# A change to a kernel

A Trainium2 kernel in Tile. Each change is traced through the code before it is run; then its result is given, and at the end why.

## The inputs

From the reference program:

~~~python
D_MODEL = 1024
BATCH = 1
SEQ = 512
DEPTH = 2
HEAD_DIM = 64
N_HEADS_MOBA = 4
N_HEADS_FOX = 4
N_HEADS_MLA = 4
N_HEADS_DIL = 4
W_MOBA = N_HEADS_MOBA * HEAD_DIM
W_FOX = N_HEADS_FOX * HEAD_DIM
W_DIL = N_HEADS_DIL * HEAD_DIM
MOBA_BLOCK = 256
MOBA_TOPK = 3
MOBA_Q_CHUNK = 64
Q_BLOCK = 128
MLA_Q_RANK = 192
MLA_KV_RANK = 128
MLA_NOPE_DIM = 64
MLA_ROPE_DIM = 32
MLA_V_DIM = 64
MLA_Q_UP = N_HEADS_MLA * (MLA_NOPE_DIM + MLA_ROPE_DIM)
MLA_KV_UP = N_HEADS_MLA * (MLA_NOPE_DIM + MLA_V_DIM)
W_MLA = N_HEADS_MLA * MLA_V_DIM
DILATED_CONFIGS = ((128, 1), (512, 4), (2048, 16))
ROPE_THETA = 10000.0
RMS_EPS = 1e-6
D_FF = -(-8 * D_MODEL // (3 * 256)) * 256
IN_SIZES = (3 * W_MOBA, 3 * W_FOX, N_HEADS_FOX, MLA_Q_RANK, MLA_KV_RANK, MLA_ROPE_DIM, 3 * W_DIL)
D_IN = 3 * W_MOBA + 3 * W_FOX + N_HEADS_FOX + MLA_Q_RANK + MLA_KV_RANK + MLA_ROPE_DIM + 3 * W_DIL
MIX_WIDTH = W_MOBA + W_FOX + W_MLA + W_DIL
kernel_name = "hybrid_parallel_heads_decoder"
def setup_inputs(seed: int = 0) -> dict:
    key = jax.random.key(seed)
    ks = jax.random.split(key, 16)
    f32 = jnp.float32
    def nrm(k, shape, fan_in):
        return jax.random.normal(k, shape, f32) * (fan_in ** -0.5)
    def gain(k, dim):
        return 1.0 + 0.02 * jax.random.normal(k, (DEPTH, dim), f32)
    x = jax.random.normal(ks[0], (BATCH, SEQ, D_MODEL), f32)
    positions = jnp.broadcast_to(jnp.arange(SEQ, dtype=jnp.int32)[None, :], (BATCH, SEQ))
    return {
        "x": x,
        "positions": positions,
        "w_in": nrm(ks[1], (DEPTH, D_MODEL, D_IN), D_MODEL),
        "b_forget": 0.1 * jax.random.normal(ks[2], (DEPTH, N_HEADS_FOX), f32),
        "g_mla_q": gain(ks[3], MLA_Q_RANK),
        "w_mla_q_up": nrm(ks[4], (DEPTH, MLA_Q_RANK, MLA_Q_UP), MLA_Q_RANK),
        "g_mla_kv": gain(ks[5], MLA_KV_RANK),
        "w_mla_kv_up": nrm(ks[6], (DEPTH, MLA_KV_RANK, MLA_KV_UP), MLA_KV_RANK),
        "w_out": nrm(ks[7], (DEPTH, MIX_WIDTH, D_MODEL), MIX_WIDTH),
        "g_pre_mix": gain(ks[8], D_MODEL),
        "g_post_mix": gain(ks[9], D_MODEL),
        "w_gate": nrm(ks[10], (DEPTH, D_MODEL, D_FF), D_MODEL),
        "w_up": nrm(ks[11], (DEPTH, D_MODEL, D_FF), D_MODEL),
        "w_down": nrm(ks[12], (DEPTH, D_FF, D_MODEL), D_FF),
        "g_pre_ffn": gain(ks[13], D_MODEL),
        "g_post_ffn": gain(ks[14], D_MODEL),
    }
def setup_inputs(seed=0):
    import zlib
    import numpy as np
    out = dict(_drawn_inputs(seed))
    spreads = {}
    factors = {'g_mla_q': 8.0, 'g_mla_kv': 7.451, 'g_post_ffn': 3.47, 'b_forget': 6.057}
    for name, (base, spread) in spreads.items():
        noise = np.random.default_rng([zlib.crc32(name.encode()), seed]).standard_normal(out[name].shape)
        drawn = base * np.exp(spread * noise) if base else spread * noise
        out[name] = __import__('jax').numpy.asarray(drawn.astype(out[name].dtype))
    for name, factor in factors.items():
        out[name] = (out[name] * factor).astype(out[name].dtype)
    return out
~~~

## The kernel

This version passes the check below.

~~~python
import math
import numpy as np
import concourse.bass as bass
import concourse.tile as tile
from concourse import mybir
from concourse._compat import with_exitstack
F32 = mybir.dt.float32
F32R = mybir.dt.float32r
I32 = mybir.dt.int32
AF = mybir.ActivationFunctionType
ALU = mybir.AluOpType
PSUM = bass.MemoryType.PSUM
P = 128
S = 512
NT = S // P
D = 1024
KD = D // P
FF = 2816
KF = FF // P
EPS = 1e-6
NEG = -1e30
C_MOBA, C_FOX, C_LAT, C_DIL = 0, 768, 1536, 1892
N_LAT = 356
NR, NTMP, NPART, WRAW, WSPL = 12, 5, 3, 5, 6
PRW = P * NT * (NT + 1) // 2
SHARE_MIX, SHARE_HEADS, SHARE_FFN = 4, 10, 2
L_CQ, L_CKV, L_KR = 4, 196, 324
K_ID, K_TRI, K_CAUSAL, K_DIL, K_SGN, K_FQ, K_FR = 0, 128, 256, 768, 1280, 1281, 1282
K_SEL = K_FR + 16
K_ROW = K_SEL + 4
K_ALL = K_ROW + 4
def _constants():
    c = np.zeros((P, K_ALL), np.float32)
    p = np.arange(P)
    c[:, K_ID:K_ID + P] = np.eye(P)
    c[:, K_TRI:K_TRI + P] = p[:, None] <= p[None, :]
    d = p[:, None] - np.arange(S)[None, :] + (S - P)
    c[:, K_CAUSAL:K_CAUSAL + S] = np.where(d >= 0, 0.0, NEG)
    m = (d <= 128).astype(int) + (d % 4 == 0) + (d % 16 == 0)
    c[:, K_DIL:K_DIL + S] = np.where((d >= 0) & (m > 0), np.log(np.maximum(m, 1)), NEG)
    c[:, K_SGN] = np.where(p % 64 < 32, -1.0, 1.0)
    c[:, K_FQ] = (10000.0 ** (-(p % 32) / 32.0)).astype(np.float32)
    c[:, K_FR:K_FR + 16] = (10000.0 ** (-np.arange(16) / 16.0)).astype(np.float32)
    r = np.arange(16)
    for o in (0, 32):
        c[o + r, K_SEL + r % 4] = 1.0
        c[o + r, K_ROW + r // 4] = -1.0
    return c
def _two_pi_parts():
    parts, rest = [], 2.0 * math.pi
    for _ in range(3):
        e = math.floor(math.log2(rest)) - 7
        v = math.floor(rest / 2.0 ** e) * 2.0 ** e
        parts.append(v)
        rest -= v
    parts.append(float(np.float32(rest)))
    return parts
def f32(ap):
    return ap.bitcast(F32)
@with_exitstack
def decoder(ctx, tc, x, positions, w_in, b_forget, g_mla_q, w_mla_q_up, g_mla_kv, w_mla_kv_up,
            w_out, g_pre_mix, g_post_mix, w_gate, w_up, w_down, g_pre_ffn, g_post_ffn, consts, out):
    nc = tc.nc
    depth = w_in.shape[0]
    keep = ctx.enter_context(tc.tile_pool(name="keep", bufs=1))
    wp = ctx.enter_context(tc.tile_pool(name="wp", bufs=1))
    small = ctx.enter_context(tc.tile_pool(name="small", bufs=8))
    ps_mm = ctx.enter_context(tc.tile_pool(name="ps_mm", bufs=3, space=PSUM))
    ps_s = ctx.enter_context(tc.tile_pool(name="ps_s", bufs=2, space=PSUM))
    ps_t = ctx.enter_context(tc.tile_pool(name="ps_t", bufs=2, space=PSUM))
    ps_o = ctx.enter_context(tc.tile_pool(name="ps_o", bufs=1, space=PSUM))
    def bank(pool, name):
        return pool.tile([P, 512], F32, name=name, tag=pool.name)
    scratch = ctx.enter_context(tc.tile_pool(name="scratch", bufs=1, space=bass.MemoryType.DRAM))
    x_mid = [scratch.tile([S, D], F32, name=f"x_mid{l}") for l in range(depth - 1)]
    def R(dt, name):
        return keep.tile([P, 512], dt, name=name, tag="ring", bufs=NR)
    def T(dt, name):
        return keep.tile([P, 512], dt, name=name, tag="temp", bufs=NTMP)
    def H(name):
        return keep.tile([P, 512], F32, name=name, tag="part", bufs=NPART)
    def slot(tag, dt, name):
        n = 6 if tag == "E" else 4
        return keep.tile([P, n, 512], dt, name=name, tag="slot" + tag)[:, 0:4, :]
    def load_x(l, t):
        xt = [R(F32, "xt") for _ in range(2)]
        src = x[0] if l == 0 else x_mid[l - 1]
        for c in range(2):
            nc.sync.dma_start(xt[c], src[t * P:(t + 1) * P, 512 * c:512 * c + 512])
        return xt
    cst = keep.tile([P, K_ALL], F32, name="cst")
    x0 = load_x(0, 0)
    nc.scalar.dma_start(cst[:, K_ID:K_TRI], consts[:, K_ID:K_TRI])
    ident = cst[:, K_ID:K_ID + P]
    tri = cst[:, K_TRI:K_TRI + P]
    ones = keep.tile([P, P], F32, name="ones")
    nc.vector.memset(ones, 1.0)
    warm = small.tile([P, 1], F32, name="warm", tag="warm", bufs=1)
    nc.scalar.activation(warm, ones[:, 0:1], AF.Square)
    mhalf = keep.tile([P, 2], F32, name="mhalf")
    nc.vector.memset(mhalf, -0.5)
    cosT = keep.tile([P, S], F32, name="cosT")
    sinT = keep.tile([P, S], F32, name="sinT")
    cosN = keep.tile([P, NT, 16], F32, name="cosN")
    sinN = keep.tile([P, NT, 16], F32, name="sinN")
    ptb = [keep.tile([P, 512], F32R, name=f"ptb{i}") for i in range(2)]
    for z in ptb:
        nc.vector.memset(f32(z[:, 0:P]), 0.0)
    cpad = keep.tile([P, P], F32, name="cpad")
    nc.gpsimd.memset(cpad, 0.0)
    sel = keep.tile([P, 4], F32R, name="sel")
    def gain(src, l, queue=nc.scalar):
        g = [R(F32, "gain") for _ in range(2)]
        for c in range(2):
            queue.dma_start(g[c], src[l:l + 1, 512 * c:512 * c + 512].broadcast_to([P, 512]))
        return g
    chunk_no = [0]
    pool_share = [SHARE_MIX]
    def weights(src, shape, into=None):
        raw = wp.tile([P] + shape, F32, name="wraw", tag="wraw", bufs=WRAW)
        if into is None:
            hi = wp.tile([P] + shape, F32R, name="whi", tag="whi", bufs=WSPL)
            lo = wp.tile([P] + shape, F32R, name="wlo", tag="wlo", bufs=WSPL)
        else:
            hi, lo = into
        nc.sync.dma_start(raw, src)
        nc.scalar.copy(hi, raw)
        chunk_no[0] += 1
        if pool_share[0] and chunk_no[0] % pool_share[0] == 0:
            nc.gpsimd.tensor_tensor(lo, raw, f32(hi), op=ALU.subtract)
        else:
            nc.vector.tensor_tensor(lo, raw, f32(hi), op=ALU.subtract)
        return hi, lo
    def weights_twice(src, shape):
        raw = wp.tile([P] + shape, F32, name="wraw", tag="wraw", bufs=WRAW)
        hi = wp.tile([P] + shape, F32R, name="whi", tag="whi", bufs=WSPL)
        lo = wp.tile([P] + shape, F32R, name="wlo", tag="wlo", bufs=WSPL)
        for i in range(2):
            nc.sync.dma_start(raw[64 * i:64 * i + 64], src)
        nc.scalar.copy(hi, raw)
        nc.vector.tensor_tensor(lo[0:64], raw[0:64], f32(hi[0:64]), op=ALU.subtract)
        return hi, lo
    def w_cols(l, c0, n, k0, kn):
        return w_in[l, k0 * P:(k0 + kn) * P, c0:c0 + n].rearrange("(k p) c -> p k c", p=P)
    def weights_v(l, c0, i):
        return weights(w_cols(l, c0, 256, 2 * i, 2), [2, 256])
    last_mm = [None]
    def mm3(ps, a_hi, a_lo, b_hi, b_lo, start, stop):
        nc.tensor.matmul(ps, a_hi, b_hi, start=start, stop=False)
        nc.tensor.matmul(ps, a_hi, b_lo, start=False, stop=False)
        last_mm[0] = nc.tensor.matmul(ps, a_lo, b_hi, start=False, stop=stop)
    def pre_norm(t, xt, g, h):
        hn, r = norm_stats(xt)
        norm_scale(xt, g, hn, r)
        return norm_turn(t, norm_transpose(hn), h)
    def norm_stats(xt):
        ss = small.tile([P, 2], F32, name="ss", tag="ss")
        hn = [T(F32, "hn") for _ in range(2)]
        for j in range(2):
            square_mean(hn[j], xt[j], ss[:, j:j + 1])
        return hn, row_rstd(ss)
    def norm_scale(xt, g, hn, r):
        for j in range(2):
            nc.vector.scalar_tensor_tensor(hn[j], xt[j], r, g[j], op0=ALU.mult, op1=ALU.mult)
        return hn
    def norm_transpose(hn):
        pts = []
        for j in range(2):
            pt = bank(ps_t, "hnT")
            for k in range(4):
                nc.tensor.transpose(pt[:, k * P:(k + 1) * P], hn[j][:, k * P:(k + 1) * P], ident)
            pts.append(pt)
        return pts
    def norm_turn(t, pts, h):
        for j in range(2):
            v = pts[j].rearrange("p (k t) -> p k t", k=4)
            hi, lo = [h[i][j][:, :, t * P:(t + 1) * P] for i in range(2)]
            last = nc.scalar.copy(hi, v), nc.vector.tensor_tensor(lo, v, f32(hi), op=ALU.subtract)
        return last
    def square_mean(junk, src, ss):
        nc.scalar.activation(junk, src, AF.Square, scale=D ** -0.5, accum_out=ss)
    def row_rstd(ss):
        r = small.tile([P, 1], F32, name="rstd", tag="rstd")
        nc.gpsimd.tensor_scalar(r, ss[:, 0:1], ss[:, 1:2], EPS, op0=ALU.add, op1=ALU.add)
        nc.gpsimd.tensor_tensor(r, r, mhalf[:, 0:1], op=ALU.pow)
        return r
    def rope_tables():
        pos = T(F32, "pos")
        posn = small.tile([P, NT], F32, name="posn", tag="posn", bufs=1)
        posi = T(I32, "posi")
        posni = small.tile([P, NT], I32, name="posni", tag="posni", bufs=1)
        nc.scalar.dma_start(posi, positions[0:1, :].broadcast_to([P, S]))
        nc.scalar.dma_start(posni, positions.rearrange("o (t p) -> p (o t)", p=P))
        nc.vector.tensor_copy(pos, posi)
        nc.vector.tensor_copy(posn, posni)
        nc.vector.tensor_scalar(pos, pos, cst[:, K_FQ:K_FQ + 1], None, op0=ALU.mult)
        angn = small.tile([P, NT * 16], F32, name="angn", tag="angn", bufs=1)
        for t in range(NT):
            nc.vector.tensor_scalar(angn[:, 16 * t:16 * (t + 1)], cst[:, K_FR:K_FR + 16], posn[:, t:t + 1], None, op0=ALU.mult)
        kn = small.tile([P, NT * 16], F32, name="kn", tag="kn", bufs=1)
        magic = 1.5 * 2.0 ** 23
        pi = 3.1415925
        for ang, k, ct, st in ((angn, kn, cosN.rearrange("p t j -> p (t j)"), sinN.rearrange("p t j -> p (t j)")),
                               (pos, f32(posi), cosT, sinT)):
            nc.vector.tensor_scalar(k, ang, 1.0 / (2.0 * math.pi), magic, op0=ALU.mult, op1=ALU.add)
            nc.vector.tensor_scalar(k, k, magic, None, op0=ALU.subtract)
            for c in _two_pi_parts():
                nc.vector.scalar_tensor_tensor(ang, k, -c, ang, op0=ALU.mult, op1=ALU.add)
            nc.vector.tensor_scalar(ang, ang, pi, -pi, op0=ALU.min, op1=ALU.max)
            nc.vector.tensor_scalar(k, ang, -1.0, None, op0=ALU.mult)
            nc.vector.tensor_tensor(k, k, ang, op=ALU.max)
            nc.vector.tensor_scalar(k, k, -1.0, math.pi / 2.0, op0=ALU.mult, op1=ALU.add)
            nc.scalar.activation(ct, k, AF.Sin)
            nc.scalar.activation(st, ang, AF.Sin)
        nc.vector.tensor_scalar(sinT, sinT, cst[:, K_SGN:K_SGN + 1], None, op0=ALU.mult)
    def mixing(l, h_in, in_slots, out_slots, w_first):
        def hh(k, ts=slice(0, S)):
            return h_in[0][k // 4][:, k % 4, ts]
        def hl(k, ts=slice(0, S)):
            return h_in[1][k // 4][:, k % 4, ts]
        mix = {}
        def proj_v(c0, tag):
            w = []
            vt = new_v(tag)
            def fetch():
                w.extend(w_first if w_first and c0 == C_FOX + 512 else [weights_v(l, c0, i) for i in range(4)])
            def step(t):
                ps = bank(ps_mm, "ps_v")
                ts = slice(t * P, (t + 1) * P)
                for k in range(KD):
                    hi, lo = w[k // 2]
                    mm3(ps[:, 0:256], hh(k, ts), hl(k, ts), hi[:, k % 2, :], lo[:, k % 2, :], k == 0, k == KD - 1)
                    yield 0.33
                put_v(vt, t, ps[:, 0:256].rearrange("p (a b d) -> p a b d", a=2, b=2))
            return vt, [(None if t else fetch, lambda t=t: step(t), 2.6) for t in range(NT)]
        def new_v(tag):
            return slot(tag, F32R, "v").rearrange("p t (c d) -> p t c d", d=64)
        def put_v(vt, t, src):
            v = vt[:, t].rearrange("p (a c) d -> p a c d", a=2)
            hi, lo = v[:, :, 0:4:3, :], v[:, :, 1:3, :]
            nc.scalar.copy(hi, src)
            nc.vector.tensor_tensor(lo, src, f32(hi), op=ALU.subtract)
        def fetch_T(c0):
            return [weights(w_cols(l, c0, P, 4 * i, 4), [4, P]) for i in range(2)]
        def proj_T(w):
            ps = bank(ps_mm, "ps_qk")
            for i in range(2):
                hi, lo = w[i]
                for j in range(4):
                    k = 4 * i + j
                    mm3(ps, hi[:, j, :], lo[:, j, :], hh(k), hl(k), k == 0, k == KD - 1)
                    yield 0.65
            return ps
        def rope(ps, scale):
            a = T(F32, "rope_a")
            b = T(F32, "rope_b")
            nc.scalar.mul(a, ps, scale)
            for i in range(4):
                o = i ^ 1
                nc.sync.dma_start(b[32 * o:32 * o + 32, :], a[32 * i:32 * i + 32, :])
            nc.vector.tensor_tensor(a, a, cosT, op=ALU.mult)
            nc.gpsimd.tensor_tensor(b, b, sinT, op=ALU.mult)
            nc.vector.tensor_tensor(a, a, b, op=ALU.add)
            return a
        def q_pair(src, scale):
            r = []
            for i in range(2):
                q = R(F32R, "q_stk")
                own, oth = slice(64 * i, 64 * i + 64), slice(64 - 64 * i, 128 - 64 * i)
                nc.scalar.mul(q[own], src[own], scale)
                nc.vector.scalar_tensor_tensor(q[oth], src[own], scale, f32(q[own]), op0=ALU.mult, op1=ALU.subtract)
                r.append(q)
            return r
        def k_pair(src):
            r = []
            kl = R(F32R, "kl_stk")
            for i in range(2):
                kh = R(F32R, "kh_stk")
                own, oth = slice(64 * i, 64 * i + 64), slice(64 - 64 * i, 128 - 64 * i)
                nc.scalar.copy(kh[own], src[own])
                nc.scalar.copy(kh[oth], src[own])
                nc.vector.tensor_tensor(kl[own], src[own], f32(kh[own]), op=ALU.subtract)
                r.append((kh, kl[own]))
            return r
        def proj_qk(c0, rotary):
            passes = {}
            q = {}
            w = {}
            def fetch(j):
                w[j] = fetch_T(c0 + P * (2 * (j % 2) + j // 2))
            def step_q(i):
                ps = yield from proj_T(w[2 * i])
                q[i] = q_pair(rope(ps, 0.125), 1.0) if rotary else q_pair(ps, 0.125)
            def step_k(i):
                ps = yield from proj_T(w[2 * i + 1])
                for j, (kh, kl) in enumerate(k_pair(rope(ps, 1.0) if rotary else ps)):
                    passes[2 * i + j] = [(q[i][j], kh), (q[i][j][64 * j:64 * j + 64], kl)]
            return passes, [(lambda j=j: fetch(j), lambda j=j: (step_k if j % 2 else step_q)(j // 2), 5.2) for j in range(4)]
        units_done = [0]
        half_mix = {}
        fox_add = {}
        def attention(e0, tag, passes, vt, bias, spans, outer, more=None):
            units = [(h, sp) for sp in spans for h in range(4)] if outer else [(h, sp) for h in range(4) for sp in spans]
            return [(attend(e0, tag, h, sp[0], sp[1], passes, vt, bias, more), sum(sp) * (sp[1] - sp[0]) + sp[1], lambda h=h: h in passes)
                    for h, sp in units]
        def run(steps):
            for fetch, go, _ in steps:
                if fetch:
                    fetch()
                for _ in go():
                    pass
        def weave(parts):
            steps = [st for _, fill in parts for st in fill]
            def stream():
                for fetch, go, _ in steps:
                    if fetch:
                        fetch()
                    yield from go()
            work = stream()
            owed = [0.0]
            def spend(cost):
                owed[0] += cost
                while owed[0] > 0:
                    got = next(work, None)
                    if got is None:
                        owed[0] = 0.0
                        return
                    owed[0] -= got
            plan = []
            for units, fill in parts:
                rate = sum(f[2] for f in fill) / sum(u[1] for u in units)
                plan += [(gen, rate * weight, ready) for gen, weight, ready in units]
            def begin(i):
                while not plan[i][2]():
                    owed[0] -= next(work)
                next(plan[i][0])
            begin(0)
            for i, (gen, cost, _) in enumerate(plan):
                if i + 1 < len(plan):
                    begin(i + 1)
                for _ in gen:
                    spend(cost / 2)
            spend(1e9)
        def attend(e0, tag, h, qa, qb, passes, vt, bias, more):
            neg = small.tile([P, NT], F32, name="neg", tag="neg", bufs=3)
            e = e0 + h // 2
            nq = qb - qa
            den = small.tile([P, nq], F32, name="den", tag="den", bufs=4)
            pr = keep.tile([P, PRW], F32, name="pr", tag="pr", bufs=2)
            offs = {}
            off = 0
            for qt in range(qa, qb):
                nk = (qt + 1) * P
                ps = bank(ps_s, "ps_s")
                w = max(256, nk)
                terms = passes[h] + ([more[h]] if more else [])
                n = len(terms)
                for i, (a, b) in enumerate(terms):
                    nc.tensor.matmul(ps[:, 0:w], a if a.shape[-1] == P else a[:, qt * P:(qt + 1) * P], b[:, 0:w],
                                     start=i == 0, stop=i == n - 1)
                p = pr[:, off:off + nk]
                nc.vector.tensor_tensor_reduce(p, ps[:, 0:nk], bias(h, qt, p), scale=-1.0, scalar=3e38,
                                               op0=ALU.add, op1=ALU.min, accum_out=neg[:, qt:qt + 1])
                nc.scalar.activation(p, p, AF.Exp, bias=neg[:, qt:qt + 1], scale=-1.0, accum_out=den[:, qt - qa:qt - qa + 1])
                offs[qt] = off
                off += nk
            nc.vector.reciprocal(den, den)
            for qt in range(qa, qb):
                p = pr[:, offs[qt]:offs[qt] + (qt + 1) * P]
                nc.gpsimd.tensor_scalar(p, p, den[:, qt - qa:qt - qa + 1], 1.0, op0=ALU.mult, op1=ALU.mult)
            yield
            ncol = (qb - qa) * P
            po = bank(ps_o, "ps_o")
            ops = {}
            def turn(blocks, hi, lo):
                pt = bank(ps_t, "pT")
                for i, (kt, qt) in enumerate(blocks):
                    nc.tensor.transpose(pt[:, i * P:(i + 1) * P], pr[:, offs[qt] + kt * P:offs[qt] + (kt + 1) * P], ident)
                n = len(blocks) * P
                nc.scalar.copy(hi, pt[:, 0:n])
                nc.vector.tensor_tensor(lo, pt[:, 0:n], f32(hi), op=ALU.subtract)
            def weigh(kt):
                mh, ml, o = ops[kt]
                v = vt[:, kt, 2 * h:2 * h + 2, :].rearrange("p a d -> p (a d)")
                nc.tensor.matmul(o, v, mh, start=kt == 0, stop=False)
                nc.tensor.matmul(o, v, ml, start=False, stop=kt == qb - 1)
            def turn_last():
                hi, lo = ptb
                turn([(qb - 1, qb - 1), (qb - 2, qb - 2), (qb - 2, qb - 1)], hi[:, P:512], lo[:, P:512])
                o = po[:, ncol - 256:ncol]
                ops[qb - 1] = (hi[:, 0:256], lo[:, 0:256], o)
                ops[qb - 2] = (hi[:, 256:512], lo[:, 256:512], o)
            units_done[0] += 1
            bufs = [[pta[:, 2 * j + i, :] for i in range(2)] for j in range(2)]
            if nq == 4:
                for kt in (0, 1):
                    n = (4 - kt) * P
                    hi, lo = [z[:, 0:n] for z in bufs[kt]]
                    turn([(kt, qt) for qt in range(kt, 4)], hi, lo)
                    ops[kt] = (hi, lo, po[:, kt * P:512])
            elif qa > 0:
                hi, lo = bufs[units_done[0] % 2]
                turn([(kt, qt) for kt in (0, 1) for qt in (qa, qa + 1)], hi, lo)
                for kt in (0, 1):
                    ops[kt] = (hi[:, 256 * kt:256 * kt + 256], lo[:, 256 * kt:256 * kt + 256], po[:, 0:ncol])
            if nq == 2:
                turn_last()
            yield
            if nq == 4:
                turn_last()
            if qb > 2:
                weigh(0)
                weigh(1)
                yield
            for kt in range(qb - 2, qb):
                weigh(kt)
            cols = slice(qa * P, qb * P)
            own, oth = slice(64 * (h % 2), 64 * (h % 2) + 64), slice(64 - 64 * (h % 2), 128 - 64 * (h % 2))
            if h % 2 == 0:
                half_mix[e, qa] = (H("mixf"), H("mixt"))
            mf, mt = half_mix[e, qa]
            nc.scalar.copy(mt[own, 0:ncol], po[oth, 0:ncol])
            nc.vector.tensor_tensor(mf[own, 0:ncol], po[own, 0:ncol], mt[own, 0:ncol], op=ALU.add)
            if h % 2 == 1:
                if e0 not in mix:
                    m = slot(tag, F32R, "mix")
                    for i in range(2):
                        mix[e0 + i] = (m[:, 2 * i, :], m[:, 2 * i + 1, :])
                mh, ml = mix[e]
                nc.scalar.copy(mh[:, cols], mf[:, 0:ncol])
                nc.gpsimd.tensor_tensor(ml[:, cols], mf[:, 0:ncol], f32(mh[:, cols]), op=ALU.subtract)
        def window(col):
            return lambda h, qt, tmp: cst[:, col + (NT - 1 - qt) * P:col + S]
        vt_fox, steps = proj_v(C_FOX + 512, out_slots[0])
        latq = slot(out_slots[3], F32, "lat")
        lat = [latq[:, t, :] for t in range(NT)]
        steps[0][0]()
        lat_hi = keep.tile([P, KD, N_LAT], F32R, name="lat_hi", tag="slotE")
        lat_lo = [slot(s, F32R, "lat_lo") for s in out_slots[1:3]]
        wl = [weights(w_in[l, k * P:(k + 1) * P, C_LAT:C_LAT + N_LAT], [N_LAT],
                      into=(lat_hi[:, k, :], lat_lo[k // 4][:, k % 4, 0:N_LAT])) for k in range(KD)]
        for t in range(NT):
            for _ in steps[t][1]():
                pass
            ps = bank(ps_mm, "ps_lat")
            ts = slice(t * P, (t + 1) * P)
            for k in range(KD):
                mm3(ps[:, 0:N_LAT], hh(k, ts), hl(k, ts), *wl[k], k == 0, k == KD - 1)
            nc.scalar.copy(lat[t][:, 0:N_LAT], ps[:, 0:N_LAT])
        fox_passes, fox_qk = proj_qk(C_FOX, False)
        run(fox_qk[:1])
        if l == 0:
            with tc.issue_after(normed[0].ins):
                nc.scalar.dma_start(cst[:, K_TRI:], consts[:, K_TRI:])
            nc.vector.tensor_copy(sel, cst[:, K_SEL:K_SEL + 4])
        bf = small.tile([P, 4], F32, name="bf", tag="bf", bufs=1)
        nc.sync.dma_start(bf, b_forget[l:l + 1, :].broadcast_to([P, 4]))
        fg = small.tile([P, NT, 4], F32, name="fg", tag="fg", bufs=1)
        ab = small.tile([P, NT, 4], F32, name="ab", tag="fab", bufs=1)
        ex = small.tile([P, NT, 4], F32, name="ex", tag="fex", bufs=1)
        up = small.tile([P, NT, 4], F32, name="up", tag="fup", bufs=1)
        for t in range(NT):
            nc.vector.tensor_tensor(fg[:, t, :], lat[t][:, 0:4], bf, op=ALU.add)
        nc.vector.tensor_scalar(ab, fg, -1.0, None, op0=ALU.mult)
        nc.vector.tensor_tensor(ab, ab, fg, op=ALU.min)
        nc.scalar.activation(ex, ab, AF.Exp)
        nc.vector.tensor_scalar(up, ex, 1.0, None, op0=ALU.add)
        nc.vector.tensor_scalar(ab, up, -1.0, None, op0=ALU.add)
        nc.vector.tensor_tensor(ex, ex, ab, op=ALU.subtract)
        nc.scalar.activation(ab, up, AF.Ln)
        nc.vector.reciprocal(up, up)
        nc.vector.tensor_tensor(ex, ex, up, op=ALU.mult)
        nc.vector.tensor_tensor(ab, ab, ex, op=ALU.add)
        nc.vector.tensor_scalar(fg, fg, 0.0, None, op0=ALU.min)
        nc.vector.tensor_tensor(fg, fg, ab, op=ALU.subtract)
        if l == 0:
            with tc.issue_after(normed[0].ins), tc.issue_after(normed[1].ins):
                rope_tables()
        gq = keep.tile([P, 192], F32, name="gq", tag="gq", bufs=1)
        gkv = keep.tile([P, P], F32, name="gkv", tag="gkv", bufs=1)
        nc.sync.dma_start(gq, g_mla_q[l:l + 1, :].broadcast_to([P, 192]))
        nc.sync.dma_start(gkv, g_mla_kv[l:l + 1, :].broadcast_to([P, P]))
        jk = T(F32, "jk")
        pq0, pq1 = bank(ps_t, "cq0T"), bank(ps_t, "cq1T")
        pkv = bank(ps_s, "ckvT")
        for t in range(NT):
            ss = small.tile([P, 2], F32, name="ss2", tag="ss2")
            zq, zkv = lat[t][:, L_CQ:L_CKV], lat[t][:, L_CKV:L_KR]
            nc.scalar.activation(jk[:, 0:192], zq, AF.Square, accum_out=ss[:, 0:1])
            nc.scalar.activation(jk[:, 192:320], zkv, AF.Square, accum_out=ss[:, 1:2])
            r = small.tile([P, 2], F32, name="r2", tag="r2")
            nc.gpsimd.tensor_scalar(r[:, 0:1], ss[:, 0:1], 1.0 / 192, EPS, op0=ALU.mult, op1=ALU.add)
            nc.gpsimd.tensor_scalar(r[:, 1:2], ss[:, 1:2], 1.0 / 128, EPS, op0=ALU.mult, op1=ALU.add)
            nc.gpsimd.tensor_tensor(r, r, mhalf, op=ALU.pow)
            nc.vector.scalar_tensor_tensor(zq, zq, r[:, 0:1], gq, op0=ALU.mult, op1=ALU.mult)
            nc.vector.scalar_tensor_tensor(zkv, zkv, r[:, 1:2], gkv, op0=ALU.mult, op1=ALU.mult)
            ts = slice(t * P, (t + 1) * P)
            nc.tensor.transpose(pq0[:, ts], lat[t][:, L_CQ:L_CQ + P], ident)
            nc.tensor.transpose(pq1[0:64, ts], lat[t][:, L_CQ + P:L_CKV], ident)
            nc.tensor.transpose(pkv[:, ts], zkv, ident)
        def split(src, rows=P):
            hi, lo = R(F32R, "sp_hi"), R(F32R, "sp_lo")
            nc.scalar.copy(hi[0:rows], src)
            nc.vector.tensor_tensor(lo[0:rows], src, f32(hi[0:rows]), op=ALU.subtract)
            return hi[0:rows], lo[0:rows]
        q0, kvT = split(pq0), split(pkv)
        q1 = R(F32R, "q1_stk")
        nc.scalar.copy(q1[0:64], pq1[0:64])
        nc.vector.tensor_tensor(q1[64:128], pq1[0:64], f32(q1[0:64]), op=ALU.subtract)
        run(fox_qk[1:2])
        wq0 = weights(w_mla_q_up[l, 0:P, :], [384])
        wq1 = weights_twice(w_mla_q_up[l, P:192, :], [384])
        wkv = weights(w_mla_kv_up[l], [512])
        nat = keep.tile([P, 8, 4, 96], F32, name="nat", tag="slotE")
        qn = [nat[:, t] for t in range(NT)]
        kn = [nat[:, NT + t] for t in range(NT)]
        vt_mla = new_v(out_slots[1])
        def rope_nat(x1, x2, c, s, o1, o2, t1):
            nc.vector.tensor_tensor(o1, x1, c, op=ALU.mult)
            nc.vector.tensor_tensor(t1, x2, s, op=ALU.mult)
            nc.vector.tensor_tensor(o1, o1, t1, op=ALU.subtract)
            nc.vector.tensor_tensor(o2, x2, c, op=ALU.mult)
            nc.vector.tensor_tensor(t1, x1, s, op=ALU.mult)
            nc.vector.tensor_tensor(o2, o2, t1, op=ALU.add)
        rk = small.tile([P, NT, 32], F32, name="rk", tag="rk", bufs=1)
        t4 = small.tile([P, NT, 16], F32, name="t4", tag="t4", bufs=1)
        kr = latq[:, :, L_KR:N_LAT]
        rope_nat(kr[:, :, 0:16], kr[:, :, 16:32], cosN, sinN, rk[:, :, 0:16], rk[:, :, 16:32], t4)
        for t in range(NT):
            ts = slice(t * P, (t + 1) * P)
            ps = bank(ps_mm, "ps_qup")
            mm3(ps[:, 0:384], q0[0][:, ts], q0[1][:, ts], wq0[0], wq0[1], True, False)
            nc.tensor.matmul(ps[:, 0:384], q1[:, ts], wq1[0], start=False, stop=False)
            nc.tensor.matmul(ps[:, 0:384], q1[0:64, ts], wq1[1][0:64], start=False, stop=True)
            qr = small.tile([P, 4, 32], F32, name="qr", tag="qr", bufs=2)
            t1 = small.tile([P, 4, 16], F32, name="t1", tag="t1", bufs=2)
            pv = ps[:, 0:384].rearrange("p (h d) -> p h d", h=4)
            nc.scalar.mul(qn[t][:, :, 0:64], pv[:, :, 0:64], 96.0 ** -0.5)
            nc.scalar.mul(qr, pv[:, :, 64:96], 96.0 ** -0.5)
            rope_nat(qr[:, :, 0:16], qr[:, :, 16:32], cosN[:, t, None, :].to_broadcast([P, 4, 16]),
                     sinN[:, t, None, :].to_broadcast([P, 4, 16]), qn[t][:, :, 64:80], qn[t][:, :, 80:96], t1)
            ps = bank(ps_mm, "ps_kvup")
            mm3(ps, kvT[0][:, ts], kvT[1][:, ts], wkv[0], wkv[1], True, True)
            kv = ps.rearrange("p (h c d) -> p h c d", h=4, c=2)
            nc.scalar.copy(kn[t][:, :, 0:64], kv[:, :, 0, :])
            put_v(vt_mla, t, ps.rearrange("p (a b c d) -> p a b c d", a=2, b=2, c=2)[:, :, :, 1, :])
            nc.vector.tensor_copy(kn[t][:, :, 64:96], rk[:, t, None, :].to_broadcast([P, 4, 32]))
        pta = slot(out_slots[3], F32R, "pta")
        mla_passes = {}
        def mla_head(h):
            qk = []
            for src in (qn, kn):
                pt = bank(ps_t, "natT")
                for t in range(NT):
                    nc.tensor.transpose(pt[0:96, t * P:(t + 1) * P], src[t][:, h, :], ident)
                qk.append(split(pt[0:96], 96))
            (qh, ql), (kh, kl) = qk
            mla_passes[h] = [(qh, kh), (ql, kh), (qh, kl)]
            yield 0.9
        heads = [(None, lambda h=h: mla_head(h), 0.9) for h in range(4)]
        vt_moba, v_moba = proj_v(C_MOBA + 512, out_slots[2])
        moba_passes, moba_qk = proj_qk(C_MOBA, True)
        dil_passes, dil_qk = proj_qk(C_DIL, True)
        psc = bank(ps_s, "ps_cum")
        fgs = fg.rearrange("p t h -> p (t h)")
        for u in range(NT):
            nc.tensor.matmul(psc[:, 4 * u:16], ones if u else tri, fgs[:, 0:16 - 4 * u], start=u == 0, stop=u == NT - 1)
        chi = small.tile([P, 16], F32R, name="chi", tag="chi", bufs=1)
        nc.vector.tensor_copy(chi, psc[:, 0:16])
        nc.vector.tensor_copy(cpad[:, 0:16], f32(chi))
        nc.vector.tensor_tensor(cpad[:, 32:48], psc[:, 0:16], f32(chi), op=ALU.subtract)
        pct = bank(ps_t, "cumT")
        nc.tensor.transpose(pct[:, 0:P], cpad, ident)
        crow = T(F32R, "crow")
        nc.vector.tensor_tensor(crow.rearrange("p (t q) -> p t q", q=P), pct[:, None, 0:P].to_broadcast([P, NT, P]),
                                cst[:, K_ROW:K_ROW + 4, None].to_broadcast([P, NT, P]), op=ALU.mult)
        for h in range(4):
            fox_add[h] = (sel[:, h:h + 1].to_broadcast([P, P]), crow)
        run(heads[:1])
        vt_dil, v_dil = proj_v(C_DIL + 512, "E")
        causal = window(K_CAUSAL)
        early, late = [2, 3, 4, 5, 0, 1], [6, 7]
        wo = {}
        xt = []
        gains = []
        h2 = []
        park = {}
        def fetch_early(c):
            room = [None] * len(early)
            if c == 0:
                q = [slot(out_slots[i], F32R, "wearly") for i in (0, 1)]
                room = [(a[:, 2 * i, :], a[:, 2 * i + 1, :]) for a in q for i in range(2)] + [None] * 2
            for e, into in zip(early, room):
                wo[e, c] = weights(w_out[l, e * P:(e + 1) * P, 512 * c:512 * c + 512], [512], into=into)
        def fetch_late(c):
            q = slot(in_slots[1 + 2 * c], F32R, "wlate")
            for i, e in enumerate(late):
                wo[e, c] = weights(w_out[l, e * P:(e + 1) * P, 512 * c:512 * c + 512], [512],
                                   into=(q[:, 2 * i, :], q[:, 2 * i + 1, :]))
        def project(t, c, es):
            ts = slice(t * P, (t + 1) * P)
            ps = bank(ps_mm, "ps_out")
            for i, e in enumerate(es):
                mm3(ps, mix[e][0][:, ts], mix[e][1][:, ts], *wo[e, c], i == 0, i == len(es) - 1)
                yield 0.65
            return ps
        def parked(t, c):
            if c == 0:
                if not park:
                    park["q"] = slot(in_slots[2], F32, "park")
                park[t, c] = park["q"][:, t, :]
            else:
                park[t, c] = keep.tile([P, PRW], F32, name="park", tag="pr", bufs=2)[:, 0:512]
            return park[t, c]
        def step_first(t, c, es):
            ps = yield from project(t, c, es)
            nc.scalar.copy(parked(t, c), ps)
        def close(t, ys):
            ss = small.tile([P, 2], F32, name="ssp", tag="ssp")
            for c in range(2):
                jk = T(F32, "jk2")
                square_mean(jk, ys[c], ss[:, c:c + 1])
                nc.vector.tensor_tensor(park[t, c], ys[c], gains[0][c], op=ALU.mult)
            r = row_rstd(ss)
            for c in range(2):
                nc.vector.scalar_tensor_tensor(xt[t][c], park[t, c], r, xt[t][c], op0=ALU.mult, op1=ALU.add)
            hn, r = norm_stats(xt[t])
            norm_scale(xt[t], gains[1], hn, r)
            def turn(behind):
                with tc.issue_after(behind.ins):
                    norm_turn(t, norm_transpose(hn), h2)
            turns.append(turn)
        turns = []
        def prepare():
            gains.extend([gain(g_post_mix, l), gain(g_pre_ffn, l)])
            xt.extend(load_x(l, t) for t in range(NT))
            h2.extend(new_h(out_slots))
            fetch_early(1)
        def step_last(t):
            ps = yield from project(t, 1, early + late)
            parked(t, 1)
            close(t, [park[t, 0], ps])
        def step_close(t):
            for c in range(2):
                ps = yield from project(t, c, late)
                nc.vector.tensor_tensor(park[t, c], ps, park[t, c], op=ALU.add)
            close(t, [park[t, 0], park[t, 1]])
        def fetch_first():
            fetch_late(0)
            fetch_late(1)
        fox = attention(2, "M0", fox_passes, vt_fox, causal, [(0, NT)], False, fox_add)
        mla = attention(4, "M1", mla_passes, vt_mla, causal, [(0, NT)], False)
        moba = attention(0, "M2", moba_passes, vt_moba, causal, [(0, NT)], False)
        dil = attention(6, in_slots[0], dil_passes, vt_dil, window(K_DIL), [(0, 2), (2, 4)], True)
        pool_share[0] = SHARE_HEADS
        weave([(fox, fox_qk[2:] + v_moba + heads[1:]),
               (mla, moba_qk[:2] + v_dil),
               (moba, moba_qk[2:] + dil_qk[:1] + [(lambda: fetch_early(0), lambda: iter(()), 0)] + dil_qk[1:]),
               (dil[0:4], [(fetch_first, lambda: step_first(2, 0, early), 3.9), (None, lambda: step_first(3, 0, early), 3.9)]),
               (dil[4:8], [(None, lambda: step_first(0, 0, early + late), 5.2), (None, lambda: step_first(1, 0, early + late), 5.2),
                           (prepare, lambda: step_last(0), 5.2), (None, lambda: step_last(1), 5.2),
                           (None, lambda: step_first(2, 1, early), 5.1)])])
        run([(None, lambda: step_first(3, 1, early), 0)])
        turns[0](last_mm[0])
        run([(None, lambda: step_close(2), 0)])
        turns[1](last_mm[0])
        run([(None, lambda: step_close(3), 0)])
        return xt, h2, turns[2:]
    def ffn(l, xt, h, turns, f_slots, after):
        fq = []
        for tag in f_slots + ["M0", "M1"]:
            q = slot(tag, F32, "f")
            fq += [q[:, i, :] for i in range(4)]
        def w_of(src, j, into=(None, None)):
            cs = slice(j * P, (j + 1) * P)
            return [weights(src[l, 4 * i * P:4 * (i + 1) * P, cs].rearrange("(k p) c -> p k c", p=P), [4, P], into=into[i])
                    for i in range(2)]
        def block(ps, w, hs):
            for k in range(KD):
                hi, lo = w[k // 4]
                mm3(ps[:, hs], hi[:, k % 4, :], lo[:, k % 4, :], h[0][k // 4][:, k % 4, hs], h[1][k // 4][:, k % 4, hs],
                    k == 0, k == KD - 1)
        pool_share[0] = SHARE_FFN
        room = keep.tile([P, 6, 512], F32R, name="w_half", tag="slotE")
        room = [room[:, i, :].rearrange("p (k c) -> p k c", c=P) for i in range(4)]
        halves = [(bank(ps_mm, "ps_g"), w_of(w_gate, 0)), (bank(ps_mm, "ps_u"), w_of(w_up, 0)),
                  (bank(ps_mm, "ps_g"), w_of(w_gate, 1)), (bank(ps_o, "ps_u"), w_of(w_up, 1, (room[0:2], room[2:4])))]
        for hs in (slice(0, 256), slice(256, 512)):
            for i, (ps, w) in enumerate(halves):
                block(ps, w, hs)
                if i % 2 == 1 and turns:
                    turns.pop(0)(last_mm[0])
        pool_share[0] = 0
        for j in range(KF):
            if j < 2:
                (pg, _), (pu, _) = halves[2 * j:2 * j + 2]
            else:
                wg, pg = w_of(w_gate, j), bank(ps_mm, "ps_g")
                block(pg, wg, slice(0, 512))
                wu, pu = w_of(w_up, j), bank(ps_mm, "ps_u")
                block(pu, wu, slice(0, 512))
            f = fq[j]
            nc.scalar.activation(f, pg, AF.Silu)
            nc.vector.tensor_tensor(f, f, pu, op=ALU.mult)
        tail = 4
        gpost = gain(g_post_ffn, l)
        acc = [[bank(p, "ps_d") for p in ps] for ps in ((ps_t, ps_t), (ps_s, ps_s), (ps_mm, ps_mm), (ps_mm, ps_o))]
        def load(j, into=None, w_into=(None, None)):
            fh, fl = into or (T(F32R, "fh"), T(F32R, "fl"))
            nc.scalar.copy(fh, fq[j])
            nc.vector.tensor_tensor(fl, fq[j], f32(fh), op=ALU.subtract)
            return fh, fl, [weights(w_down[l, j * P:(j + 1) * P, 512 * c:512 * c + 512], [512], into=w_into[c]) for c in range(2)]
        def step(t, j, fh, fl, w, cs=(0, 1)):
            ts = slice(t * P, (t + 1) * P)
            for c in cs:
                mm3(acc[t][c], fh[:, ts], fl[:, ts], w[c][0], w[c][1], j == 0, j == KF - 1)
        for j in range(KF - tail):
            ops = load(j)
            for t in range(NT):
                step(t, j, *ops)
        room = [q[:, i, :] for tag in ("M2", f_slots[0], f_slots[3]) for q in [slot(tag, F32R, "tail")] for i in range(4)]
        ops = [load(KF - tail + i, room[2 * i:2 * i + 2], (room[8:10], room[10:12]) if i == tail - 1 else (None, None))
               for i in range(tail)]
        for t in range(NT):
            for c in range(2):
                for i in range(tail):
                    step(t, KF - tail + i, *ops[i], cs=(c,))
            y = [R(F32, "y") for _ in range(2)]
            ss = small.tile([P, 2], F32, name="ssp", tag="ssp")
            for c in range(2):
                jk = T(F32, "jk3")
                square_mean(jk, acc[t][c], ss[:, c:c + 1])
                nc.vector.tensor_tensor(y[c], acc[t][c], gpost[c], op=ALU.mult)
            r = row_rstd(ss)
            for c in range(2):
                nc.vector.scalar_tensor_tensor(xt[t][c], y[c], r, xt[t][c], op0=ALU.mult, op1=ALU.add)
            after(t)
    def new_h(slots):
        tiles = [slot(s, F32R, "h") for s in slots]
        return (tiles[0:2], tiles[2:4])
    set_a, set_b = ["0", "1", "2", "3"], ["4", "5", "6", "7"]
    g = gain(g_pre_mix, 0, nc.sync)
    h = new_h(set_a)
    xt = {0: x0}
    w_first = []
    with tc.manual_schedule(engines={mybir.EngineType.Activation, mybir.EngineType.DVE, mybir.EngineType.Pool}):
        st, tr = {}, {}
        for o in "s0 a0 w0 w1 t0 s1 w2 w3 a1 s2 t1 a2 s3 t2 a3 t3".split():
            t = int(o[1])
            if o[0] == "s":
                if t:
                    xt[t] = load_x(0, t)
                st[t] = norm_stats(xt[t])
            elif o[0] == "a":
                tr[t] = norm_transpose(norm_scale(xt[t], g, *st[t]))
            elif o[0] == "w":
                w_first.append(weights_v(0, C_FOX + 512, t))
            else:
                normed = norm_turn(t, tr[t], h)
    for l in range(depth):
        pool_share[0] = SHARE_MIX
        xt, h, turns = mixing(l, h, set_a, set_b, w_first if l == 0 else None)
        nxt = []
        def after(t):
            dst = out[0] if l + 1 == depth else x_mid[l]
            for c in range(2):
                nc.sync.dma_start(dst[t * P:(t + 1) * P, 512 * c:512 * c + 512], xt[t][c])
            if l + 1 < depth:
                if not nxt:
                    nxt.append(gain(g_pre_mix, l + 1))
                    nxt.append(new_h(set_b))
                pre_norm(t, xt[t], nxt[0], nxt[1])
        ffn(l, xt, h, turns, set_a, after)
        if nxt:
            h = nxt[1]
        set_a, set_b = set_b, set_a
_INS = ["x", "positions", "w_in", "b_forget", "g_mla_q", "w_mla_q_up", "g_mla_kv", "w_mla_kv_up", "w_out",
        "g_pre_mix", "g_post_mix", "w_gate", "w_up", "w_down", "g_pre_ffn", "g_post_ffn"]
def kernel(**inputs):
    import concourse.bacc as bacc
    from concourse.bass_utils import run_bass_kernel_spmd
    nc = bacc.Bacc("TRN2", target_bir_lowering=False, num_devices=1)
    arrays, args = {}, []
    named = [(n, np.ascontiguousarray(inputs[n])) for n in _INS] + [("consts", _constants())]
    for name, a in named:
        arrays[f"in_{name}_dram"] = a
        args.append(nc.dram_tensor(f"in_{name}_dram", a.shape, mybir.dt.from_np(a.dtype), kind="ExternalInput").ap())
    o = nc.dram_tensor("out_0_dram", (1, S, D), F32, kind="ExternalOutput").ap()
    with tile.TileContext(nc) as tc:
        decoder(tc, *args, o)
    r = run_bass_kernel_spmd(nc, [arrays], core_ids=[0])
    return r.results[0]["out_0_dram"]
~~~

## The check

Each version is built for the chip and then run in the instruction-level simulator with its race detector on. The run must end, and the outputs must be finite and agree with the reference within bounds. A version can fail by a data race, a semaphore race, a deadlock, NaN or inf, wrong values, a read of memory that it has not written, or a refusal by the build. The simulator fills memory that was never written with NaN and refuses most reads of bytes that still belong to an earlier tile. Tile gives a tile its slot at its first write; tiles of one tag take their slots in the order in which the code first writes them, while other ready work may be reordered; a deadlock over slots is found when the kernel is built.

## Change 1, to the kernel above

~~~diff
--- before.py
+++ after.py
@@ -21,7 +21,8 @@
 NEG = -1e30
 C_MOBA, C_FOX, C_LAT, C_DIL = 0, 768, 1536, 1892
 N_LAT = 356
-NR, NTMP, NPART, WRAW, WSPL = 12, 5, 3, 5, 6
+NR, NTMP, NPART, WRAW, WSPL = 12, 4, 2, 5, 6
+NKL = 2
 PRW = P * NT * (NT + 1) // 2
 SHARE_MIX, SHARE_HEADS, SHARE_FFN = 4, 10, 2
 L_CQ, L_CKV, L_KR = 4, 196, 324
@@ -106,6 +107,11 @@
     ptb = [keep.tile([P, 512], F32R, name=f"ptb{i}") for i in range(2)]
     for z in ptb:
         nc.vector.memset(f32(z[:, 0:P]), 0.0)
+    klz = [[keep.tile([P, 512], F32R, name=f"klz{i}{j}") for j in range(NKL)] for i in range(2)]
+    klz_turn = [0]
+    for i in range(2):
+        for z in klz[i]:
+            nc.gpsimd.memset(f32(z[64 - 64 * i:128 - 64 * i]), 0.0)
     cpad = keep.tile([P, P], F32, name="cpad")
     nc.gpsimd.memset(cpad, 0.0)
     sel = keep.tile([P, 4], F32R, name="sel")
@@ -257,7 +263,7 @@
             nc.scalar.mul(a, ps, scale)
             for i in range(4):
                 o = i ^ 1
-                nc.sync.dma_start(b[32 * o:32 * o + 32, :], a[32 * i:32 * i + 32, :])
+                nc.scalar.dma_start(b[32 * o:32 * o + 32, :], a[32 * i:32 * i + 32, :])
             nc.vector.tensor_tensor(a, a, cosT, op=ALU.mult)
             nc.gpsimd.tensor_tensor(b, b, sinT, op=ALU.mult)
             nc.vector.tensor_tensor(a, a, b, op=ALU.add)
@@ -273,14 +279,16 @@
             return r
         def k_pair(src):
             r = []
-            kl = R(F32R, "kl_stk")
+            turn = klz_turn[0] % NKL
+            klz_turn[0] += 1
             for i in range(2):
                 kh = R(F32R, "kh_stk")
+                kl = klz[i][turn]
                 own, oth = slice(64 * i, 64 * i + 64), slice(64 - 64 * i, 128 - 64 * i)
                 nc.scalar.copy(kh[own], src[own])
                 nc.scalar.copy(kh[oth], src[own])
                 nc.vector.tensor_tensor(kl[own], src[own], f32(kh[own]), op=ALU.subtract)
-                r.append((kh, kl[own]))
+                r.append((kh, kl))
             return r
         def proj_qk(c0, rotary):
             passes = {}
@@ -294,7 +302,7 @@
             def step_k(i):
                 ps = yield from proj_T(w[2 * i + 1])
                 for j, (kh, kl) in enumerate(k_pair(rope(ps, 1.0) if rotary else ps)):
-                    passes[2 * i + j] = [(q[i][j], kh), (q[i][j][64 * j:64 * j + 64], kl)]
+                    passes[2 * i + j] = [(q[i][j], kh), (q[i][j], kl)]
             return passes, [(lambda j=j: fetch(j), lambda j=j: (step_k if j % 2 else step_q)(j // 2), 5.2) for j in range(4)]
         units_done = [0]
         half_mix = {}
@@ -476,8 +484,8 @@
         if l == 0:
             with tc.issue_after(normed[0].ins), tc.issue_after(normed[1].ins):
                 rope_tables()
-        gq = keep.tile([P, 192], F32, name="gq", tag="gq", bufs=1)
-        gkv = keep.tile([P, P], F32, name="gkv", tag="gkv", bufs=1)
+        gains_lat = R(F32, "gqkv")
+        gq, gkv = gains_lat[:, 0:192], gains_lat[:, 192:320]
         nc.sync.dma_start(gq, g_mla_q[l:l + 1, :].broadcast_to([P, 192]))
         nc.sync.dma_start(gkv, g_mla_kv[l:l + 1, :].broadcast_to([P, P]))
         jk = T(F32, "jk")
~~~

### Trace

1. Hunks in order.
- Constants: `NTMP` 5 to 4 (tag "temp"), `NPART` 3 to 2 (tag "part"), new `NKL = 2`.
- New `klz[i][j]`: four untagged [128, 512] F32R tiles, with half of each zeroed on GpSimd.
- `rope`: four 32-partition DMAs move from the sync queue to the scalar queue.
- `k_pair`: `kl` leaves the ring and becomes `klz[i][turn]`. The returned operand is the whole tile.
- `step_k`: the second pass pairs the whole `q[i][j]` with the whole `kl`.
- `gq`, `gkv`: their own tags go; they become columns 0:192 and 192:320 of one ring tile.

2. Space: does the kernel still fit? Bytes per partition, before:
- ring 24576, temp 10240, part 6144, running total 40960.
- Eleven 4x512 slots 90112 and slotE 12288: 143360.
- cst, 1306 floats padded, 5248: 148608. ones 512, mhalf 32, cosT/sinT 4096, cosN/sinN 512, ptb 4096, cpad 512, sel 32: 158400.
- gq and gkv 1280, pr 2 x 5120: 169920.
- wraw, whi, wlo 17 x 2048 = 34816: 204736.
- small, padded to 32 bytes, about 4768: 209504.

The change subtracts 2048 + 2048 + 1280 and adds 8192, so about 212320. The Trainium skill's SBUF page gives 224 KiB less a 16 KiB descriptor scratch, about 208 KiB = 212992. About 670 bytes remain. It fits, narrowly; a few builder constants would not fill that.

3. Are the zero halves where the contraction needs them? For i = 0, `z[64 - 64 * i:128 - 64 * i]` is 64:128 and `own` is 0:64. For i = 1 the zeros are 0:64 and `own` is 64:128. `kl[own]` never touches the zero half, so zeros last both layers and every row is written before the matmul reads it. The memset is GpSimd into SBUF, legal, through an F32 view like the one used on `ptb`.

4. Is the product the same? `q[own]` holds the rounded q and `q[oth]` the remainder. With j = 0, rows 0:64 give q_hi times k_lo, as before; rows 64:128 give q_lo times 0.0, which is zero because q_lo is finite. The pass with `kh` is unchanged. In `attend`, `a.shape[-1]` is 512 for q, so the query slice is taken, and `b[:, 0:w]` is in range. Values hold.

5. Could a later `k_pair` overwrite a `klz` before the code's earlier readers? Turns run fox 0, fox 1, moba 0, moba 1, dil 0, dil 1 as 0, 1, 0, 1, 0, 1. The scores of a head are traced at its `begin`.
- moba pair 0 reuses turn 0 in the mla stretch. Fox heads 0 and 1 were begun in the first two units.
- moba pair 1 reuses turn 1 after all fox heads have begun.
- dil pair 0 (turn 0) is the fourth costed moba step: its `k_pair` falls at about 20.8 of 31.2, with 7.8 spent per unit, hence in unit 2. moba heads 0 and 1 are already begun.
- dil pair 1 (turn 1) ends at 31.2, in unit 3. `begin(i + 1)` starts head 3 before unit 2 spends anything.
- Both dil spans read dil's own data, and nothing rewrites it until layer 1, where the count 6 gives turn 0 again.

Thus every overwrite follows its readers in program order, and Tile orders the write after those reads. With one buffer this would have been wrong at moba pair 1; with two it is right.

6. Four temps: does a holder wait for a later temp?
- Opening: `s0` and `s1` take four. `s2` needs the first two, released by the transposes traced at `a0`, before it in the manual order. `s3` needs those of `a1`, also earlier.
- `rope_tables` takes two and releases them. `jk` takes one. `crow` stays through fox scores, leaving three; each rope takes two.
- `close(0)`: two `jk2`, then hn 0 (two, kept until `turns[0]`). `close(1)`: two `jk2` in the other two, which are junk and free after the Square; hn 1 takes those. All four are now held.
- Next temp asked is `jk2` of `close(2)`, after `turns[0](last_mm[0])` frees hn 0. `close(3)` comes after `turns[1]`. The FFN then holds hn 2 and hn 3, both popped in the first half loop before the first `fh`.
- FFN: `fh`, `fl` two sets; at the end two `jk3` and two hn per t. The hn transposes need `ps_t`, which `acc[0]` has given up.

It is an exact fit, with no cycle.

7. Two part buffers: `half_mix` takes a pair at an even head and releases it after the odd head's `ml` subtract. The units finish in order, and for dil `outer` visits h 0 to 3 within a span, so one pair is live at a time. The subtract needs only the mix slot; dil's in_slots[0] is read last by projections traced earlier. This costs overlap only.

8. Ring demand: q_stk 2, gqkv 1, splits 5, kh 2 is 10 of 12 in the latent stretch. Each `k_pair` now takes two long-lived tiles instead of three. At `prepare`, 4 gains and 8 xt wait for the dil q and kh tiles, 8 now instead of 10. The new tile is read by `zq` and `zkv` for four t and released before the weave. Both read ranges are written by the two DMAs, and columns 320:512 are never read. No new wait closes on itself.

9. The `rope` DMAs on the scalar queue: Trainium skill's DMA page lists ACT as a hardware-descriptor issuer for plain copies. Issue order alone would not protect `a`, written by `nc.scalar.mul` just before on that engine, nor the in-place cosT multiply after. Tile tracks both, as it does for `b` into the GpSimd multiply, and the four DMAs write disjoint quadrants covering 128 rows.

10. The DVE subtract into `kl[own]` keeps both inputs on the same start partition as before, so no new quadrant mismatch arises.

11. Forecast: no certain fault is found. The riskiest new access is the whole-tile read of `klz`, closed by the memset of the opposite half and the two-turn rotation of step 5. What remains is the space margin and the exact fit of four temps. A pass is expected.

Verdict before the run: it passes the check (chance of passing: 83 in 100).

### Result

The version passed the check. It also gave the right result on a Trainium2 chip.

## Why change 1 passed

A near version deadlocked:

~~~text
DeadlockException: Deadlock detected!
Tile y_5823 (needed by I-5828, InstTensorTensor from kernel.py::741) is waiting for a slot of tag 'ring' of pool 'keep' (bufs=10); all of that tag's slots are held by gain_5012, gain_5013, xt_2877, xt_2878, xt_2881, xt_2882, xt_2885, xt_2886, xt_2889, xt_2890.
Tile whi_6469 (needed by I-6472, InstTensorCopy from kernel.py::133) is waiting for a slot of tag 'whi' (without tag= or offset=, a tile's tag is its name) of pool 'wp' (bufs=6); all of that tag's slots are held by whi_6066, whi_6072, whi_6078, whi_6084, whi_6337, whi_6343.
[cut]
~~~

From that version to this one:

~~~diff
--- before.py
+++ after.py
@@ -22,5 +22,5 @@
 C_MOBA, C_FOX, C_LAT, C_DIL = 0, 768, 1536, 1892
 N_LAT = 356
-NR, NTMP, NPART, WRAW, WSPL = 10, 5, 2, 5, 6
+NR, NTMP, NPART, WRAW, WSPL = 12, 4, 2, 5, 6
 NKL = 2
 PRW = P * NT * (NT + 1) // 2
@@ -485,6 +485,6 @@
             with tc.issue_after(normed[0].ins), tc.issue_after(normed[1].ins):
                 rope_tables()
-        gq = keep.tile([P, 192], F32, name="gq", tag="gq", bufs=1)
-        gkv = keep.tile([P, P], F32, name="gkv", tag="gkv", bufs=1)
+        gains_lat = R(F32, "gqkv")
+        gq, gkv = gains_lat[:, 0:192], gains_lat[:, 192:320]
         nc.sync.dma_start(gq, g_mla_q[l:l + 1, :].broadcast_to([P, 192]))
         nc.sync.dma_start(gkv, g_mla_kv[l:l + 1, :].broadcast_to([P, P]))
~~~

The forecast of a pass holds. The tightest place is the end of `ffn`. There `gpost` holds two "ring" tiles and `xt` eight, and `y = [R(F32, "y") for _ in range(2)]` needs two more: 12. `xt[t]` frees only after the add that reads `y`, and `gpost` serves every t. `NR, NTMP, NPART, WRAW, WSPL = 12, 4, 2, 5, 6` gives exactly 12.

The near version had 10. Its message shows `y_5823` waiting while `gain_5012`, `gain_5013` and eight `xt` tiles hold all ten; the `whi` wait is likely a consequence.

Rule, from the message and the code: once all slots of a tag are held, a tile gets one only when an earlier tile of its tag releases it.

The 12 slots had to be paid for. By the trace's bytes the version takes 212320 of about 208 KiB. Own tags for `gq` and `gkv` would add 1280, to 213600, and a fifth temp 2048, so `gains_lat = R(F32, "gqkv")` and `NTMP` at 4 together let 12 fit. That tile is dead long before `y`, its readers ending with the loop over t that transposes `lat`.

Layer 0's next gain also fits: after `y` of t = 0 is read, its two slots serve `nxt[0]`, and `pre_norm` then frees `xt[0]` for the next `y`. `klz` stays right by its two turns.

The trace in hindsight. Step 2's byte sum and step 5's rotation carry the pass. Step 8 counts the ring in the latent stretch and at `prepare` but omits the `ffn` tail of 2 + 8 + 2 = 12, the place where the near version deadlocked; "No new wait closes on itself" was therefore right but not fully shown.

Step 5 is false in "With one buffer this would have been wrong at moba pair 1". moba heads 0 and 1 are begun before that write, since the `begin` of moba head 2 is what pulls it in. One buffer would break at dil pair 1, because dil heads 0 and 1 are scored again in span (2, 4), after that write (not run). Step 5 also places the dil pair 1 write in unit 3. `k_pair` runs only on the pull after the last yield, and each `proj_v` step yields 8 x 0.33 = 2.64 against a cost of 2.6, so by these costs the write falls in the first dil unit; all moba heads are begun by then, so the conclusion stands.

The result settles the doubts on the space margin and the exact fit of four temps.

To carry over. When a change moves buffer counts between tags to pay for new tiles, count for each tag the tiles live together at every stage, the end of the FFN included, against `bufs`, and then total the bytes again.
